# A change to a kernel

A Trainium2 kernel in Tile for eight cores. Each change is traced through the code before it is run; then its result is given, and at the end why.

## The inputs

From the reference program:

~~~python
D_MODEL = 1024
BATCH = 1
SEQ = 256
DEPTH = 2
N_MIXERS = 2
ALPHA = (2 * DEPTH) ** 0.25
BETA = (8 * DEPTH) ** -0.25
LN_EPS = 1e-5
N_A = (DEPTH + 1) // 2
N_B = DEPTH // 2
D_FF = 2816
ML_HEADS = 4
ML_DQK = D_MODEL // (2 * ML_HEADS)
ML_DV = D_MODEL // ML_HEADS
ML_QK = ML_HEADS * ML_DQK
ML_PROJ = 2 * ML_QK + 2 * D_MODEL + 4 * ML_HEADS
CHUNK = 64
HEAD_DIM = 64
N_Q_HEADS = D_MODEL // HEAD_DIM
N_KV_HEADS = 4
GROUP = N_Q_HEADS // N_KV_HEADS
WINDOW = 128
BLOCK = 128
AT_PROJ = (N_Q_HEADS + 2 * N_KV_HEADS) * HEAD_DIM
MASK_VALUE = -1e30
kernel_name = "hybrid_mlstm_swa_macaron_deepnorm"
_drawn_inputs = setup_float32
def setup_float32(seed: int = 0) -> dict:
    key = jax.random.key(0)
    ks = jax.random.split(key, 16)
    nrm = jax.random.normal
    x = nrm(ks[0], (BATCH, SEQ, D_MODEL), jnp.float32)
    ffn_w_in = nrm(ks[1], (DEPTH, 2, D_MODEL, 2 * D_FF), jnp.float32) * D_MODEL ** -0.5
    ffn_w_out = nrm(ks[2], (DEPTH, 2, D_FF, D_MODEL), jnp.float32) * (D_FF ** -0.5 * BETA)
    ln_g = 1.0 + 0.02 * nrm(ks[3], (DEPTH, 3, D_MODEL), jnp.float32)
    ln_b = 0.02 * nrm(ks[4], (DEPTH, 3, D_MODEL), jnp.float32)
    ml_w_in = nrm(ks[5], (N_A, D_MODEL, ML_PROJ), jnp.float32) * D_MODEL ** -0.5
    ml_w_in = ml_w_in.at[..., 2 * ML_QK:2 * ML_QK + D_MODEL].multiply(BETA)
    f_off = jnp.linspace(3.0, 6.0, ML_HEADS, dtype=jnp.float32)
    zero = jnp.zeros((ML_HEADS,), jnp.float32)
    gate_off = jnp.stack([zero, f_off, zero, f_off])
    ml_gate_b = (0.1 * nrm(ks[6], (N_A, 4, ML_HEADS), jnp.float32) + gate_off).reshape(N_A, 4 * ML_HEADS)
    ml_norm_g = 1.0 + 0.02 * nrm(ks[7], (N_A, D_MODEL), jnp.float32)
    ml_w_out = nrm(ks[8], (N_A, D_MODEL, D_MODEL), jnp.float32) * (D_MODEL ** -0.5 * BETA)
    at_w_in = nrm(ks[9], (N_B, D_MODEL, AT_PROJ), jnp.float32) * D_MODEL ** -0.5
    at_w_in = at_w_in.at[..., (N_Q_HEADS + N_KV_HEADS) * HEAD_DIM:].multiply(BETA)
    at_sink = 0.5 * nrm(ks[10], (N_B, N_Q_HEADS), jnp.float32)
    at_w_out = nrm(ks[11], (N_B, D_MODEL, D_MODEL), jnp.float32) * (D_MODEL ** -0.5 * BETA)
    return {"x": x, "ffn_w_in": ffn_w_in, "ffn_w_out": ffn_w_out, "ln_g": ln_g, "ln_b": ln_b,
            "ml_w_in": ml_w_in, "ml_gate_b": ml_gate_b, "ml_norm_g": ml_norm_g, "ml_w_out": ml_w_out,
            "at_w_in": at_w_in, "at_sink": at_sink, "at_w_out": at_w_out}
def setup_float32(seed=0):
    import zlib
    import numpy as np
    out = dict(_drawn_inputs(seed))
    spreads = {}
    factors = {'ml_norm_g': 27.101, 'at_sink': 22.947}
    for name, (base, spread) in spreads.items():
        noise = np.random.default_rng([zlib.crc32(name.encode()), seed]).standard_normal(out[name].shape)
        drawn = base * np.exp(spread * noise) if base else spread * noise
        out[name] = __import__('jax').numpy.asarray(drawn.astype(out[name].dtype))
    for name, factor in factors.items():
        out[name] = (out[name] * factor).astype(out[name].dtype)
    return out
def setup_inputs():
    return {k: jnp.asarray(v).astype(jnp.bfloat16) for k, v in setup_float32(0).items()}
~~~

## The kernel

This version passes the check below.

~~~python
import ml_dtypes
import numpy as np
import concourse.bass as bass
from concourse import mybir
BF = mybir.dt.bfloat16
F32 = mybir.dt.float32
ALU = mybir.AluOpType
ACTF = mybir.ActivationFunctionType
AX = mybir.AxisListType
G8 = [list(range(8))]
D, S, NC8, P = 1024, 256, 8, 128
FF, FS = 2816, 352
ALPHA = 4 ** 0.25
EPS = 1e-5
KT = [(0, 128), (128, 128), (256, 96)]
BIG = 1e30
def input_shard_spec():
    return {}
def _tables():
    i = np.arange(128)
    out = np.zeros((2, 128, 640), np.float32)
    for h in range(2):
        ua = (i[:, None] <= i[None, :]) if h == 1 else (i[:, None] >= i[None, :])
        ua = ua.astype(np.float32)
        t, s = i[:, None], i[None, :]
        own = -np.abs(t - s).astype(np.float32)
        if h == 0:
            d = 128 + s - t
            oth = np.where(d <= 128, -d, -BIG)
        else:
            d = 128 + t - s
            oth = np.where(d <= 128, -d, -BIG)
        out[h, :, 0:128] = ua
        out[h, :, 128:256] = ua.T
        out[h, :, 256:384] = own
        out[h, :, 384:512] = oth
        out[h, :, 512:640] = np.eye(128)
    sl = np.exp2(-8.0 * np.arange(1, 17) / 16).astype(np.float32).reshape(4, 1, 4)
    return out, np.ascontiguousarray(np.broadcast_to(sl, (4, 128, 4)))
def kernel(tc, ins, outs):
    from contextlib import ExitStack
    nc = tc.nc
    x, out = ins["x"], outs[0]
    w_in, w_out = ins["ffn_w_in"], ins["ffn_w_out"]
    pid = nc.partition_id()
    half = pid % 2
    oth = 1 - half
    head = pid // 2
    tabA, tabS = _tables()
    tabB = nc.inline_tensor(tabA[:, :, 0:256].astype(ml_dtypes.bfloat16), name="tab_b")
    tabA = nc.inline_tensor(tabA[:, :, 256:512].astype(ml_dtypes.bfloat16), name="tab_a")
    tabS = nc.inline_tensor(tabS, name="tab_s")
    tabI = nc.inline_tensor(np.eye(128).astype(ml_dtypes.bfloat16), name="tab_i")
    p_ = np.arange(128)
    tabM = nc.inline_tensor(np.concatenate([
        (p_[:, None] // 8 == p_[None, :] // 8) / D,
    ], 1).astype(ml_dtypes.bfloat16), name="tab_m")
    with ExitStack() as es:
        wp = es.enter_context(tc.sbuf_pool(name="wp", bufs=1))
        sp = es.enter_context(tc.sbuf_pool(name="sp", bufs=2))
        pp = es.enter_context(tc.psum_pool(name="pp", bufs=4))
        ps = es.enter_context(tc.psum_pool(name="ps", bufs=3))
        def T(shape, dt, name):
            return wp.tile(list(shape), dt, name=name)
        def PM(shape=(128, 512), dt=F32):
            return pp.tile(list(shape), dt, name="pm", tag="pm")
        def PS(shape=(128, 512), dt=F32):
            return ps.tile(list(shape), dt, name="pst", tag="pst")
        def W(shape, dt, tag, bufs=2):
            return sp.tile(list(shape), dt, name=tag, tag=tag, bufs=bufs)
        pw = es.enter_context(tc.psum_pool(name="pw", bufs=1))
        dm = pw.tile([128, 512], F32, name="dm")
        E_ = mybir.EngineType
        es.enter_context(tc.manual_schedule(engines={E_.PE, E_.Activation, E_.DVE, E_.Pool}))
        nc.scalar.preload_act_table_set("natural_log_exp_and_others")
        identb = T([128, 128], BF, "identb")
        xrow = T([128, 2, D], BF, "xrow")
        xv = x[0].rearrange("(a p) c -> p a c", p=128)
        nc.sync.dma_start(out=identb[:], in_=tabI[:, :])
        nc.scalar.dma_start(out=xrow[:, :, 0:512], in_=xv[:, :, 0:512])
        nc.sync.dma_start(out=xrow[:, :, 512:1024], in_=xv[:, :, 512:1024])
        def ffn_tiles():
            wf.append((W((128, 8, 2, FS), BF, "wi"), W((128, 3, D), BF, "wo")))
        def load_ffn0(engs):
            ffn_tiles()
            a, b = wf[0]
            src = w_in[0, 0].rearrange("(c p) (u f) -> p c u f", p=128, u=2)
            for c in range(8):
                engs[c % len(engs)].dma_start(out=a[:, c, :, :], in_=src[:, c, :, bass.ds(pid * FS, FS)])
            for i, (o, m) in enumerate(KT):
                engs[i % len(engs)].dma_start(out=b[0:m, i, :], in_=w_out[0, 0][bass.ds(pid * FS + o, m), :])
        def load_wi(f, qs, gate):
            a = wf[f][0]
            src = w_in[f // 2, f % 2].rearrange("(c p) (u f) -> p c u f", p=128, u=2)
            nc.gpsimd.tensor_copy(a[0:1, 4 * qs[0][0], qs[0][1], 0:1], gate)
            for q, u in qs:
                nc.sync.dma_start(out=a[:, 4 * q:4 * q + 4, u, :], in_=src[:, 4 * q:4 * q + 4, u, bass.ds(pid * FS, FS)])
        def load_wo(f, gate):
            b = wf[f][1]
            wsrc = w_out[f // 2, f % 2]
            nc.gpsimd.tensor_copy(b[0:1, 0, 0:1], gate)
            nc.sync.dma_start(out=b[:, 0:2, :], in_=wsrc[bass.ds(pid * FS, 256), :].rearrange("(c p) n -> p c n", p=128))
            nc.sync.dma_start(out=b[0:96, 2, :], in_=wsrc[bass.ds(pid * FS + 256, 96), :])
        QA, QB = ((0, 0), (0, 1)), ((1, 0), (1, 1))
        wf = []
        load_ffn0([nc.gpsimd, nc.sync])
        tab = T([128, 256], BF, "tab")
        tabU = T([128, 256], BF, "tabU")
        slp = T([128, 4], F32, "slp")
        mtab = T([128, 128], BF, "mtab")
        prm = T([128, 128], BF, "prm")
        nc.vector.memset(prm[:], 0.0)
        nc.sync.dma_start(out=prm[0:48, :], in_=ins["ln_g"][:, :, :].flatten().rearrange("(r q) -> r q", q=128))
        nc.sync.dma_start(out=prm[48:96, :], in_=ins["ln_b"][:, :, :].flatten().rearrange("(r q) -> r q", q=128))
        nc.sync.dma_start(out=prm[96:98, :], in_=ins["ml_norm_g"][:, :].rearrange("a (r q) -> (a r) q", q=128)[bass.ds(head * 2, 2), :])
        mlsrc = ins["ml_w_in"][0].rearrange("(c p) n -> p c n", p=128)
        mwq = T([128, 8, 128], BF, "mwq")
        mwk = T([128, 8, 128], BF, "mwk")
        mwv = T([128, 8, 256], BF, "mwv")
        mwg16 = T([128, 8, 16], BF, "mwg16")
        mwog = T([128, 8, 256], BF, "mwog")
        mwo = T([128, 2, D], BF, "mwo")
        gb16 = T([128, 16], BF, "gb16")
        snk = T([128, 4], BF, "snk")
        nc.sync.dma_start(out=mwg16[:], in_=mlsrc[:, :, 3072:3088])
        nc.sync.dma_start(out=gb16[:], in_=ins["ml_gate_b"][0:1, :].broadcast_to([128, 16]))
        nc.sync.dma_start(out=tabU[:], in_=tabB[bass.ds(half, 1), :, :].rearrange("a p c -> (a p) c"))
        nc.sync.dma_start(out=mwk[:], in_=mlsrc[:, :, bass.ds(head * 128 + 512, 128)])
        nc.sync.dma_start(out=mwq[:], in_=mlsrc[:, :, bass.ds(head * 128, 128)])
        for q in range(2):
            nc.sync.dma_start(out=mwv[:, 4 * q:4 * q + 4, :], in_=mlsrc[:, 4 * q:4 * q + 4, bass.ds(head * 256 + 1024, 256)])
        def load_ml2(gate):
            for t in (mwo[0:1, 0, 0:1], mwog[0:1, 0, 0:1]):
                nc.gpsimd.tensor_copy(t, gate)
            for q in range(2):
                nc.sync.dma_start(out=mwo[:, q, :], in_=ins["ml_w_out"][0, bass.ds(head * 256 + q * 128, 128), :])
            for q in range(2):
                nc.sync.dma_start(out=mwog[:, 4 * q:4 * q + 4, :], in_=mlsrc[:, 4 * q:4 * q + 4, bass.ds(head * 256 + 2048, 256)])
        def load_ml3(gate):
            for t in (slp[0:1, 0:1], snk[0:1, 0:1], tab[0:1, 0:1], mtab[0:1, 0:1]):
                nc.gpsimd.tensor_copy(t, gate)
            nc.sync.dma_start(out=slp[:], in_=tabS[bass.ds(head, 1), :, :].rearrange("a p c -> (a p) c"))
            nc.sync.dma_start(out=snk[:], in_=ins["at_sink"][0:1, bass.ds(head * 4, 4)].broadcast_to([128, 4]))
            nc.sync.dma_start(out=tab[:], in_=tabA[bass.ds(half, 1), :, :].rearrange("a p c -> (a p) c"))
            nc.sync.dma_start(out=mtab[:], in_=tabM[:, :])
        atsrc = ins["at_w_in"][0].rearrange("(c p) n -> p c n", p=128)
        awq = T([128, 8, 256], BF, "awq")
        awk = T([128, 8, 2, 64], BF, "awk")
        awv = T([128, 8, 64], BF, "awv")
        awo = T([128, 2, D], BF, "awo")
        dsl = T([128, 4, 2, 128], BF, "dsl")
        slh = T([128, 4], BF, "slh")
        slr = T([128, 4], F32, "slr")
        snkf = T([128, 4], F32, "snkf")
        nsnk = T([128, 4], F32, "nsnk")
        vz = T([128, 2, 2, 128], BF, "vz")
        def load_attn(gate):
            nc.gpsimd.tensor_copy(awq[0:1, 0, 0:1], gate)
            for q in range(2):
                nc.sync.dma_start(out=awq[:, 4 * q:4 * q + 4, :], in_=atsrc[:, 4 * q:4 * q + 4, bass.ds(head * 256, 256)])
        def load_akv(gate):
            nc.gpsimd.tensor_copy(awk[0:1, 0, 0, 0:1], gate)
            nc.sync.dma_start(out=awk[:, :, 0, :], in_=atsrc[:, :, bass.ds(head * 64 + 1024, 64)])
            nc.sync.dma_start(out=awv[:], in_=atsrc[:, :, bass.ds(head * 64 + 1280, 64)])
        def load_awo(gate):
            nc.gpsimd.tensor_copy(awo[0:1, 0, 0:1], gate)
            for q in range(2):
                nc.sync.dma_start(out=awo[:, q, :], in_=ins["at_w_out"][0, bass.ds(head * 256 + q * 128, 128), :])
        def prep_attn():
            nc.gpsimd.tensor_copy(slh[:], slp[:])
            nc.gpsimd.tensor_sub(slr[:], slp[:], slh[:])
            nc.gpsimd.tensor_copy(snkf[:], snk[:])
            nc.gpsimd.tensor_scalar(nsnk[:], snk[:], -1.0, None, ALU.mult)
            nc.gpsimd.memset(vz[:], 0.0)
            sh32 = W((128, 4), F32, "sh32", 1)
            nc.gpsimd.tensor_copy(sh32[:], slh[:])
            for g in range(4):
                nc.gpsimd.tensor_scalar(dsl[:, g, 0, :], identb[:], sh32[:, g:g + 1], None, ALU.mult)
                nc.gpsimd.tensor_scalar(dsl[:, g, 1, :], identb[:], slr[:, g:g + 1], None, ALU.mult)
        rvf = [[T([128, 8, 8, 16], BF, f"rv{f}{s}") for s in range(2)] for f in range(4)]
        rvm = [[T([128, 8, 8, 8], BF, f"rm{f}{s}") for s in range(2)] for f in range(2)]
        xg = [[T([128, 8, 8, 16], BF, f"xg{f}{s}") for s in range(2)] for f in range(5)]
        fa = [T([64, 8, 2, 128], BF, f"fa{s}") for s in range(2)]
        shared = [t[:] for grp in rvf + rvm + xg + [fa] for t in grp]
        cc = es.enter_context(tc.collective(replica_groups=G8, shared_outs=shared, sems=len(shared)))
        sem_of = {id(t): cc.sems[i] for i, t in enumerate(t for grp in rvf + rvm + xg + [fa] for t in grp)}
        def send(dst, src, **kw):
            sm = sem_of[id(dst)]
            n = cc.remote_dma_broadcast_einops(dst[:], src, remote_sem=sm, **kw)
            cc.wait_inc(sm, n, acquire=[dst[:]])
        warm0 = T([128, 512], BF, "warm0")
        nc.vector.memset(warm0[:], 0.0)
        for _ in range(4):
            nc.tensor.matmul(dm[:], warm0[:, 0:128], warm0[:], start=True, stop=True)
        xT0 = T([128, 8, 2, 128], BF, "xT0")
        for c in range(8):
            tp = PM((128, 2, 128), BF)
            for a in range(2):
                nc.tensor.transpose(tp[:, a, :], xrow[:, a, c * 128:(c + 1) * 128], identb[:])
            src = tp[:].rearrange("p h (r j) -> p h r j", j=8)
            dst = xT0[:, c].rearrange("p s (r h j) -> p h (s r) j", h=2, j=8)
            if c % 2 == 0:
                nc.vector.tensor_copy(dst, src)
            else:
                nc.scalar.copy(dst, src)
        onesb = T([128, 128], BF, "onesb")
        nc.vector.memset(onesb[:], 1.0 / D)
        epsln = T([128, 1], F32, "epsln")
        nc.vector.memset(epsln[:], EPS / (ALPHA * ALPHA))
        eps1 = T([128, 1], F32, "eps1")
        nc.vector.memset(eps1[:], EPS)
        one1 = T([128, 1], F32, "one1")
        nc.vector.memset(one1[:], 1.0)
        par = T([128, 128], F32, "par")
        gb5 = T([128, 2, 128], F32, "gb5")
        def last_norm_params():
            gp_ = PS((128, 2, 128))
            for k in range(2):
                sel = W((128, 16, 8), BF, "sel5")
                nc.scalar.copy(sel[:], identb[:, 40 + 48 * k:48 + 48 * k].unsqueeze(1).broadcast_to([128, 16, 8]))
                nc.tensor.matmul(gp_[:, k, :], sel[:].rearrange("p t c -> p (t c)"), prm[:], start=True, stop=True)
            nc.scalar.copy(gb5[:], gp_[:])
        def warm(src, n):
            f = 1
            for d in src.shape[1:]:
                f *= d
            v = src if f >= 512 else src.unsqueeze(1).broadcast_to([128, 512 // f] + list(src.shape[1:]))
            for _ in range(n):
                nc.tensor.matmul(dm[:, 0:512], identb[:], v, start=True, stop=True)
        ctr = [0]
        def evac(dst, src, scale):
            ctr[0] += 1
            if ctr[0] % 2:
                nc.vector.tensor_scalar(dst, src, scale, None, ALU.mult)
            else:
                nc.scalar.mul(dst, src, scale)
        def center_sum(w, m, act=False):
            a = W((128, 1), F32, "wmean", 6)
            j = W((128, D), BF, "wjunk")
            if act:
                nc.scalar.activation(j[0:m], w, ACTF.Copy, scale=1.0 / D, accum_out=a[0:m])
            else:
                nc.vector.tensor_scalar(j[0:m], w, 1.0 / D, 0.0, ALU.mult, ALU.add, accum_out=a[0:m])
            return w, a[0:m]
        def center_sub(wa, eng=None):
            (eng or nc.vector).tensor_scalar(wa[0], wa[0], wa[1], None, ALU.subtract)
        def center_w(w, m):
            center_sub(center_sum(w, m))
        def center_x(s, xo, dst=None):
            mp = PS((128, 1, 16))
            for c in range(8):
                nc.tensor.matmul(mp[:, 0, :], onesb[:], xo[:, c, :], start=(c == 0), stop=(c == 7))
            if dst is None:
                dst = W((128, 8, 16), BF, f"xc{s}")[:]
            nc.vector.tensor_sub(dst, xo[:], mp[:].broadcast_to([128, 8, 16]))
            return dst
        def ln_params(li):
            return (par[:, li * 8:li * 8 + 8].unsqueeze(2).broadcast_to([128, 8, 16]),
                    par[:, 48 + li * 8:56 + li * 8].unsqueeze(2).broadcast_to([128, 8, 16]))
        def ln_raw(li, s, xown, parts, res, wm=0):
            pool = PM if s else PS
            zp = pool((128, 8, 16))
            nc.tensor.matmul(zp[:], identb[:], xown, start=True, stop=False)
            for i, p in enumerate(parts):
                nc.tensor.matmul(zp[:], identb[:], p, start=False, stop=(i == len(parts) - 1))
            g, b = ln_params(li)
            sq = W((128, 8, 16), BF, f"sq{s}")
            nc.scalar.square(sq[:], zp[:])
            zb = W((128, 8, 16), BF, f"zb{s}")
            nc.vector.tensor_copy(zb[:], zp[:])
            yield
            st = pool((128, 2, 16))
            for k, v in enumerate((zb, sq)):
                for c in range(8):
                    nc.tensor.matmul(st[:, k, :], onesb[:], v[:, c, :], start=(c == 0), stop=(c == 7))
            if wm:
                warm(sq[:].rearrange("p c t -> p (c t)"), wm)
            mu = W((128, 1, 16), F32, f"mu{s}")
            nc.vector.tensor_copy(mu[:, 0, :], st[:, 0, :])
            m2 = W((128, 16), F32, f"m2{s}")
            nc.scalar.square(m2[:], st[:, 0, :])
            zc = W((128, 8, 16), F32, f"zc{s}")
            nc.vector.tensor_sub(zc[:], zp[:], mu[:].broadcast_to([128, 8, 16]))
            var = W((128, 16), F32, f"var{s}")
            nc.vector.tensor_sub(var[:], st[:, 1, :], m2[:])
            rs = W((128, 1, 16), F32, f"rs{s}")
            nc.scalar.activation(var[:], var[:], ACTF.Ln, bias=epsln[:])
            nc.scalar.activation(rs[:, 0, :], var[:], ACTF.Exp, scale=-0.5)
            nc.vector.tensor_mul(zc[:], zc[:], g)
            yield
            nc.vector.tensor_mul(zc[:], zc[:], rs[:].broadcast_to([128, 8, 16]))
            yield
            xo = T([128, 8, 16], BF, f"xo{li}{s}")
            nc.vector.tensor_add(xo[:], zc[:], b)
            res[s] = xo
        def ln_steps(li, s, xc, parts, res, wm=0):
            zp = PS((128, 8, 16))
            nc.tensor.matmul(zp[:], identb[:], xc, start=True, stop=False)
            for i, p in enumerate(parts):
                nc.tensor.matmul(zp[:], identb[:], p, start=False, stop=(i == len(parts) - 1))
            g, b = ln_params(li)
            sq = W((128, 8, 16), BF, f"sq{s}")
            nc.scalar.square(sq[:], zp[:])
            zc = W((128, 8, 16), F32, f"zc{s}")
            nc.vector.tensor_mul(zc[:], zp[:], g)
            yield
            st = PS((128, 16))
            for c in range(8):
                nc.tensor.matmul(st[:], onesb[:], sq[:, c, :], start=(c == 0), stop=(c == 7))
            if wm:
                warm(sq[:].rearrange("p c t -> p (c t)"), wm)
            var = W((128, 16), F32, f"var{s}")
            rs = W((128, 1, 16), F32, f"rs{s}")
            nc.scalar.activation(var[:], st[:], ACTF.Ln, bias=epsln[:])
            nc.scalar.activation(rs[:, 0, :], var[:], ACTF.Exp, scale=-0.5)
            yield
            nc.vector.tensor_mul(zc[:], zc[:], rs[:].broadcast_to([128, 8, 16]))
            yield
            xo = T([128, 8, 16], BF, f"xo{li}{s}")
            nc.vector.tensor_add(xo[:], zc[:], b)
            res[s] = xo
        def last_ln(s, xown, parts):
            zt = PS((128, 128))
            for i, p in enumerate([xown] + parts):
                nc.tensor.matmul(zt[:], p, identb[:], start=(i == 0), stop=(i == len(parts)))
            sq = W((128, 128), F32, f"sqt{s}")
            sv = W((128, 1), BF, f"svt{s}")
            with nc.allow_low_precision(reason="the sum is rounded once, when it is written"):
                nc.scalar.activation(sq[:], zt[:], ACTF.Square, accum_out=sv[:])
            zg = W((128, 128), F32, f"zgt{s}")
            nc.vector.tensor_mul(zg[:], zt[:], gb5[:, 0, :])
            yield
            st = PS((128, 1))
            nc.tensor.matmul(st[:], mtab[:], sv[:], start=True, stop=True)
            rs = W((128, 1), F32, f"rst{s}")
            nc.scalar.activation(rs[:], st[:], ACTF.Ln, bias=epsln[:])
            nc.scalar.activation(rs[:], rs[:], ACTF.Exp, scale=-0.5)
            xt = W((128, 128), BF, f"xt{s}")
            nc.vector.scalar_tensor_tensor(xt[:], zg[:], rs[:], gb5[:, 1, :], ALU.mult, ALU.add)
            yield xt
        def sum_ln2(li, gi, xown, parts, wm, steps, order):
            res = {}
            its = [steps(li, s, xown[s], parts[s], res, wm[s]) for s in range(2)]
            left = [4, 4]
            for s in order:
                next(its[s], None)
                left[s] -= 1
                if left[s] == 0:
                    gather(gi, s, res[s])
            return [res[0], res[1]]
        def glu_a(m, g, u, dve=True):
            n = g.shape[-1]
            sg = W((128, 128), F32, "sg", 4)
            gu = W((128, 128), F32, "gu", 4)
            sv = sg[0:m, 0:n]
            nc.scalar.activation(sv, g, ACTF.Exp, scale=-1.0)
            if dve:
                nc.vector.tensor_copy(gu[0:m, 0:n], u)
                nc.vector.tensor_mul(gu[0:m, 0:n], gu[0:m, 0:n], g)
            nc.scalar.activation(sv, sv, ACTF.Ln, bias=one1[0:m, :])
            nc.scalar.activation(sv, sv, ACTF.Exp, scale=-1.0)
            return sv, gu[0:m, 0:n], u, g
        def glu_d(hT, i, m, sg, dve=True):
            nc.vector.tensor_mul(hT[0:m, i, :], sg[0], sg[1])
        sent = {}
        def down_steps(f, s, hrhs, yp=None):
            b = wf[f][1]
            if yp is None:
                yp = [PM((128, 4, 128)) for _ in range(2)]
            for i, (o, m) in enumerate(KT):
                for dc in range(8):
                    nc.tensor.matmul(yp[dc // 4][:, dc % 4, :], b[0:m, i, dc * 128:(dc + 1) * 128], hrhs(i, m),
                                     start=(i == 0 and dc % 4 == 0), stop=(i == 2), skip_group_check=True)
                if i < 2:
                    yield i
            ys = W((128, 8, 8, 16), BF, f"ys{s}")
            sent[(f, s)] = ys[0:1, 0, 0, 0:1]
            for q in range(2):
                dst = (ys[:].rearrange("p s c t -> p (s c t)").rearrange("p (s t c) -> p c s t", s=8, c=8)[:, q * 4:q * 4 + 4] if f == 3 else
                       ys[:, :, q * 4:q * 4 + 4, :].rearrange("p s c t -> p c s t"))
                evac(dst, yp[q][:].rearrange("p c (s t) -> p c s t", s=8), 0.5 / ALPHA)
            send(rvf[f][s], ys[:], rearrange="R p S c t -> S p R c t")
        def ffn_down(f, s, hrhs, yp=None, fill=None):
            for i in down_steps(f, s, hrhs, yp):
                if fill is not None:
                    warm(fill(i), 1)
        def up_mm(f, s, xs, i, mid=None):
            a = wf[f][0]
            o, m = KT[i]
            gu = PM((128, 2, 128))
            for u in range(2):
                for c in range(8):
                    nc.tensor.matmul(gu[0:m, u, :], a[:, c, u, o:o + m], xs[:, :, c, :], start=(c == 0), stop=(c == 7))
                if u == 0 and mid is not None:
                    mid()
            return m, gu[0:m, 0, :], gu[0:m, 1, :]
        def gather(gi, s, xo):
            send(xg[gi][s], xo[:], repeat="R p c t -> S p R c t")
        def ffn(f, li, gi, xown, after, pre=None, last=False, hooks={}, xc=None):
            hs = [W((128, 3, 128), BF, f"hT{s}") for s in range(2)]
            d0, d1 = (down_steps(f, s, lambda i, m, s=s: hs[s][0:m, i, :]) for s in range(2))
            def mm(s, i, mid=None):
                return up_mm(f, s, xg[gi][s], i, mid)
            xc = list(xc or [])
            def glu(s, i, gu):
                glu_d(hs[s], i, gu[0], glu_a(*gu))
                if (s, i) in hooks:
                    hooks[(s, i)]()
            def run(steps):
                for _ in steps:
                    pass
            glu(0, 0, mm(0, 0))
            if not last and not xc:
                xc.append(center_x(0, xown[0]))
            if pre is not None:
                next(pre)
            glu(0, 1, mm(0, 1, None if pre is None else lambda: xown.append(next(pre))))
            glu(0, 2, mm(0, 2))
            if not last and len(xc) < 2:
                xc.append(center_x(1, xown[1]))
            if pre is not None:
                next(d0)
                next(d0)
            gu = mm(1, 0)
            if pre is None:
                glu(1, 0, gu)
            run(d0)
            if pre is not None:
                glu(1, 0, gu)
            for i in (1, 2):
                glu(1, i, mm(1, i))
            if last:
                lasts = [last_ln(s, xown[s][:], [rvf[f][s][:, r].rearrange("p a b -> p (a b)") for r in range(8)]) for s in range(2)]
                next(d1)
                next(lasts[0])
                run(d1)
                after(0, next(lasts[0]))
                next(lasts[1])
                after(1, next(lasts[1]))
                return None, None
            res = {}
            r0, r1 = (ln_steps(li, s, xc[s], [rvf[f][s][:, r] for r in range(8)], res) for s in range(2))
            if pre is not None:
                next(d1)
                next(r0)
                run(d1)
            else:
                next(r0)
                next(d1)
            run(r0)
            after(0, res[0])
            run(d1)
            warm(hs[1][:, 0:2, :].rearrange("p a t -> p (a t)"), 4 if pre is None else 2)
            def tail():
                next(r1)
                yield
                run(r1)
                after(1, res[1])
                yield res[1]
            return [res[0]], tail()
        a0 = wf[0][0]
        gus = [PM((128, 2, 256)) for _ in range(3)]
        hT0 = T([128, 3, 256], BF, "hT0")
        def up0(c, i):
            o, m = KT[i]
            for u in range(2):
                nc.tensor.matmul(gus[i][0:m, u, :], a0[:, c, u, o:o + m], xT0[:, c].rearrange("p s t -> p (s t)"),
                                 start=(c == 0 and u == 0), stop=(c == 7), skip_group_check=True)
        for c in range(5):
            for i in range(3):
                up0(c, i)
        sgs = []
        for i in range(3):
            for c in range(5, 8):
                up0(c, i)
            m = KT[i][1]
            sg = T([128, 256], F32, f"sg0{i}")[0:m, :]
            gu = T([128, 256], F32, f"gu0{i}")[0:m, :]
            gp0, up_ = gus[i][0:m, 0, :], gus[i][0:m, 1, :]
            sgs.append((sg, gu, one1[0:m, :]))
            def mul0(k):
                nc.vector.tensor_mul(hT0[0:KT[k][1], k, :], sgs[k][0], sgs[k][1])
            nc.scalar.activation(sg, gp0, ACTF.Exp, scale=-1.0)
            if i > 0:
                nc.scalar.activation(sgs[i - 1][0], sgs[i - 1][0], ACTF.Exp, scale=-1.0)
            nc.scalar.activation(sg, sg, ACTF.Ln, bias=sgs[i][2])
            nc.vector.tensor_copy(gu, up_)
            if i > 0:
                mul0(i - 1)
            nc.vector.tensor_mul(gu, gu, gp0)
            if i == 2:
                nc.scalar.activation(sg, sg, ACTF.Exp, scale=-1.0)
                mul0(2)
        ds = [down_steps(0, s, lambda i, m, s=s: hT0[0:m, i, s * 128:(s + 1) * 128], yp)
              for s, yp in enumerate(([PM((128, 4, 128)), PS((128, 4, 128))], [PS((128, 4, 128)), PS((128, 4, 128))]))]
        for i in range(3):
            for d in ds:
                next(d, None)
        load_ml2(sent[(0, 1)])
        uA, uB = tabU[:, 0:128], tabU[:, 128:256]
        nU = T([128, 3, 128], BF, "nU")
        nc.gpsimd.memset(nU[:, 0, :], -1.0)
        nc.gpsimd.tensor_scalar(nU[:, 1:3, :].rearrange("p a t -> p (a t)"), tabU[:], -1.0, None, ALU.mult)
        mskA = T([128, 128], BF, "mskA")
        mskB = T([128, 128], BF, "mskB")
        nc.gpsimd.tensor_scalar(mskA[:], uB, -1.0, BIG, ALU.add, ALU.mult)
        nc.gpsimd.tensor_scalar(mskB[:], uA, -1.0, BIG, ALU.add, ALU.mult)
        wgt = T([128, 8, 4], BF, "wgt")
        gb4 = T([128, 4], BF, "gb4")
        gwv = mwg16[:].rearrange("p c (d f h) -> p c d f h", d=2, f=2)
        gbv = gb16[:].rearrange("p (d f h) -> p d f h", d=2, f=2)
        for col, (dd, fi) in enumerate(((oth, 1), (half, 1), (oth, 0), (half, 0))):
            nc.gpsimd.tensor_copy(wgt[:, :, col:col + 1], gwv[:, :, bass.ds(dd, 1), fi, bass.ds(head, 1)].rearrange("p c a b -> p c (a b)"))
            nc.gpsimd.tensor_scalar(gb4[:, col:col + 1], gbv[:, bass.ds(dd, 1), fi, bass.ds(head, 1)].rearrange("p a b -> p (a b)"),
                                    D / 128.0, None, ALU.mult)
        pt = PM((128, 128), BF)
        nc.tensor.transpose(pt[:], prm[:], identb[:])
        nc.vector.tensor_copy(par[:], pt[:])
        warm(hT0[:, 0:2, :].rearrange("p a t -> p (a t)"), 3)
        xo = sum_ln2(0, 0, [xT0[:, :, s, bass.ds(pid * 16, 16)] for s in range(2)],
                     [[rvf[0][s][:, r] for r in range(8)] for s in range(2)], (0, 6), ln_raw, (0, 1, 0, 1, 0, 0, 1, 1))
        warm(xo[1][:].rearrange("p c t -> p (c t)"), 3)
        gt0 = xo[1][0:1, 0, 0:1]
        ffn_tiles()
        load_wo(1, gt0)
        load_wi(1, QA + QB, gt0)
        ffn_tiles()
        load_wo(2, gt0)
        load_ml3(gt0)
        cw1 = center_sum(mwo[:, 1, :], 128)
        cw0 = center_sum(mwo[:, 0, :], 128, True)
        center_sub(cw1)
        center_sub(cw0, nc.gpsimd)
        xN = T([128, 8, 2, 2, 64], BF, "xN")
        def repack(gi, s):
            for w, hh in enumerate((half, oth)):
                nc.vector.tensor_copy(xN[:, :, w, s, :].rearrange("p c (r j) -> p c r j", j=8),
                                      xg[gi][s][:, :, :, bass.ds(hh * 8, 8)].rearrange("p r c j -> p c r j"))
        def xnat(c, w):
            return xN[:, c, w].rearrange("p s t -> p (s t)")
        def kproj(w, kT, s, pool=PM):
            kp = pool((128, 2, 64))
            for h in range(2):
                for c in range(8):
                    nc.tensor.matmul(kp[:, h, :], w(c), xN[:, c, h, s, :], start=(c == 0), stop=(c == 7))
            nc.scalar.copy(kT[:, :, s, :], kp[:])
        def qproj(w, qT, s, scale=None, pool=PM, act=False):
            qp = pool((128, 64))
            for c in range(8):
                nc.tensor.matmul(qp[:], w(c), xN[:, c, 0, s, :], start=(c == 0), stop=(c == 7))
            o = qT[:, s * 64:(s + 1) * 64]
            if scale is None:
                (nc.scalar.copy if act else nc.vector.tensor_copy)(o, qp[:])
            else:
                nc.vector.tensor_scalar(o, qp[:], scale, None, ALU.mult)
        def out_proj(mi, oT, w, li, xown, gi, idle=None):
            for s in range(2):
                ym = W((128, 8, 8, 8), BF, f"ym{s}")
                for q in range(2):
                    yp = PM((128, 4, 64))
                    for e in range(4):
                        dc = q * 4 + e
                        for k in range(2):
                            nc.tensor.matmul(yp[:, e, :], w[:, k, dc * 128:(dc + 1) * 128], oT[k][:, s * 64:(s + 1) * 64], start=(k == 0), stop=(k == 1))
                    evac(ym[:, :, q * 4:q * 4 + 4, :].rearrange("p s c t -> p c s t"),
                         yp[:].rearrange("p c (s t) -> p c s t", s=8), 1.0 / ALPHA)
                send(rvm[mi][s], ym[:], rearrange="R p S c t -> S p R c t")
            xc = [center_x(s, xown[s]) for s in range(2)]
            if idle is not None:
                idle()
            if mi == 0:
                warm(ym[:].rearrange("p s c t -> p (s c t)"), 1)
            rr = [rvm[mi][s][:].rearrange("p (e h) c t -> p e c h t", h=2) for s in range(2)]
            res = sum_ln2(li, gi, xc, [[rr[s][:, e] for e in range(4)] for s in range(2)], (2, 3), ln_steps, (0, 1, 0, 1, 0, 0, 1, 1))
            return res
        def mlstm(gi, xown):
            kT = T([128, 2, 2, 64], BF, "mkT")
            qT = T([128, 128], BF, "mqT")
            repack(gi, 0)
            repack(gi, 1)
            kproj(lambda c: mwk[:, c, :], kT, 0)
            qproj(lambda c: mwq[:, c, :], qT, 0)
            gt = PS((128, 2, 4))
            for w in range(2):
                nc.tensor.matmul(gt[:, w, :], onesb[:], gb4[:], start=True, stop=False)
                for c in range(8):
                    nc.tensor.matmul(gt[:, w, :], xnat(c, w), wgt[:, c, :], start=False, stop=(c == 7))
            vsb = T([128, 2, 256], BF, "vsb")
            vps = [None, None]
            def vproj(w, cs):
                if cs[0] == 0:
                    vps[w] = PM((128, 256))
                for c in cs:
                    nc.tensor.matmul(vps[w][:], xnat(c, w), mwv[:, c, :], start=(c == 0), stop=(c == 7))
            ab = W((128, 2, 2), F32, "ab", 1)
            ih = W((128, 2, 2, 2), BF, "ih", 1)
            nc.scalar.activation(ab[:], gt[:, :, 0:2], ACTF.Abs)
            nc.scalar.activation(ab[:], ab[:], ACTF.Exp, scale=-1.0)
            nc.scalar.activation(ab[:], ab[:], ACTF.Ln, bias=one1[:])
            lf = W((128, 2, 2), F32, "lf", 1)
            lh = W((128, 2, 2, 2), BF, "lh", 1)
            nc.vector.tensor_copy(ih[:, 0], gt[:, :, 2:4])
            nc.vector.tensor_sub(ih[:, 1], gt[:, :, 2:4], ih[:, 0])
            nc.vector.scalar_tensor_tensor(lf[:], gt[:, :, 0:2], 0.0, ab[:], ALU.min, ALU.subtract)
            nc.vector.tensor_copy(lh[:, 0], lf[:])
            nc.vector.tensor_sub(lh[:, 1], lf[:], lh[:, 0])
            kproj(lambda c: mwk[:, c, :], kT, 1)
            b = wf[1][1]
            cws = [center_sum(b[:, 0, :], 128, True)]
            vproj(0, (0, 1))
            apA = PM((128, 2, 128))
            apB = PS((128, 128))
            def bc(col):
                return col.broadcast_to([128, 128])
            nc.tensor.matmul(apA[:, 0, :], identb[:], mskA[:], start=True, stop=False, skip_group_check=True)
            nc.tensor.matmul(apB[:], identb[:], mskB[:], start=True, stop=False, skip_group_check=True)
            for j in range(2):
                nc.tensor.matmul(apA[:, 0, :], bc(ih[:, j, 0, 0:1]), identb[:], start=False, stop=False, skip_group_check=True)
                nc.tensor.matmul(apA[:, 1, :], bc(ih[:, j, 1, 0:1]), identb[:], start=False, stop=False, skip_group_check=True)
                nc.tensor.matmul(apB[:], bc(ih[:, j, 0, 1:2]), identb[:], start=False, stop=False, skip_group_check=True)
            for j in range(2):
                nc.tensor.matmul(apA[:], bc(lh[:, j, 1, 0:1]), nU[:, 0:2, :], start=False, stop=False, skip_group_check=True)
                nc.tensor.matmul(apA[:, 0, :], bc(lh[:, j, 0, 0:1]), nU[:, 1, :], start=False, stop=(j == 1), skip_group_check=True)
            for j in range(2):
                nc.tensor.matmul(apB[:], bc(lh[:, j, 0, 1:2]), nU[:, 2, :], start=False, stop=(j == 1), skip_group_check=True)
            gc = PS((128, 2))
            for j in range(2):
                nc.tensor.matmul(gc[:, 0:1], nU[:, 1, :], lh[:, j, 0, 0:1], start=(j == 0), stop=False, skip_group_check=True)
                nc.tensor.matmul(gc[:, 0:1], nU[:, 0, :], lh[:, j, 1, 0:1], start=False, stop=False, skip_group_check=True)
                nc.tensor.matmul(gc[:, 1:2], nU[:, 2, :], lh[:, j, 0, 1:2], start=False, stop=(j == 1), skip_group_check=True)
            qproj(lambda c: mwq[:, c, :], qT, 1, act=True)
            vproj(0, (2, 3))
            sps = PM((128, 2, 128))
            nc.tensor.matmul(sps[:], qT[:], kT[:].rearrange("p w s t -> p (w s t)"), start=True, stop=True)
            vproj(0, (4, 5, 6, 7))
            vproj(1, tuple(range(6)))
            cm = W((128, 2), F32, "cm", 1)
            ncm = W((128, 2), F32, "ncm", 1)
            dA = W((128, 3, 128), F32, "dA", 1)
            pm_ = W((128, 3, 128), BF, "pmat", 1)
            den = W((128, 2), F32, "den", 1)
            sc = 128 ** -0.5
            em = W((128, 2), F32, "em", 1)
            nc.vector.tensor_reduce(cm[:, 0:1], apA[:], axis=AX.XY, op=ALU.max)
            nc.vector.tensor_reduce(cm[:, 1:2], apB[:], axis=AX.X, op=ALU.max)
            nc.vector.tensor_scalar(ncm[:, 0:1], cm[:, 0:1], 0.0, -1.0, ALU.max, ALU.mult)
            nc.scalar.activation(dA[:, 0:2, :], apA[:], ACTF.Exp, bias=ncm[:, 0:1])
            nc.vector.tensor_scalar(ncm[:, 1:2], cm[:, 1:2], 0.0, -1.0, ALU.max, ALU.mult)
            nc.scalar.activation(dA[:, 2, :], apB[:], ACTF.Exp, bias=ncm[:, 1:2])
            nc.vector.tensor_add(em[:], ncm[:], gc[:])
            nc.scalar.activation(em[:], em[:], ACTF.Exp)
            nc.vector.scalar_tensor_tensor(pm_[:, 0:2, :], sps[:], sc, dA[:, 0:2, :], ALU.mult, ALU.mult, accum_out=den[:, 0:1])
            nc.vector.scalar_tensor_tensor(pm_[:, 2, :], sps[:, 0, :], sc, dA[:, 2, :], ALU.mult, ALU.mult, accum_out=den[:, 1:2])
            nc.scalar.copy(vsb[:, 0, :], vps[0][:])
            ptp = PM((128, 3, 128), BF)
            for k in range(3):
                nc.tensor.transpose(ptp[:, k, :], pm_[:, k, :], identb[:])
            vproj(1, (6, 7))
            nc.scalar.copy(vsb[:, 1, :], vps[1][:])
            op_ = [PS((128, 128)) for _ in range(2)]
            def oproj(h, cs):
                for c in cs:
                    nc.tensor.matmul(op_[h][:], xnat(c, 0), mwog[:, c, h * 128:(h + 1) * 128], start=(c == 0), stop=(c == 7))
            oproj(0, range(4))
            pts = W((128, 3, 128), BF, "pts", 1)
            nc.vector.tensor_copy(pts[:], ptp[:])
            nc.vector.scalar_tensor_tensor(em[:], den[:], -1.0, em[:], ALU.mult, ALU.max)
            nc.vector.tensor_max(den[:], den[:], em[:])
            nc.vector.reciprocal(den[:], den[:])
            hp = [PM((128, 256)) for _ in range(2)]
            nc.tensor.matmul(hp[1][:], pts[:, 2, :], vsb[:, 0, :], start=True, stop=True)
            nc.tensor.matmul(hp[0][:], pts[:, 0, :], vsb[:, 0, :], start=True, stop=False)
            nc.tensor.matmul(hp[0][:], pts[:, 1, :], vsb[:, 1, :], start=False, stop=True)
            oproj(0, range(4, 8))
            oproj(1, range(8))
            hs = W((128, 256), F32, "hs", 1)
            nc.scalar.activation(hs[:], hp[1][:], ACTF.Copy, scale=den[:, 1:2])
            nc.vector.scalar_tensor_tensor(hs[:], hp[0][:], den[:, 0:1], hs[:], ALU.mult, ALU.add)
            bs = W((128, 6), F32, "bs", 1)
            mv = W((128, 2), F32, "mv", 1)
            nc.vector.bn_stats(bs[:], hs[:])
            nc.vector.bn_aggr(mv[:], bs[:])
            sig = [W((128, 128), F32, f"sig{h}", 1) for h in range(2)]
            rs = W((128, 1), F32, "mrs", 1)
            nc.scalar.activation(sig[0][:], op_[0][:], ACTF.Exp, scale=-1.0)
            nc.scalar.activation(sig[0][:], sig[0][:], ACTF.Ln, bias=one1[:])
            nc.scalar.activation(sig[1][:], op_[1][:], ACTF.Exp, scale=-1.0)
            nc.scalar.activation(sig[0][:], sig[0][:], ACTF.Exp, scale=-1.0)
            nc.scalar.activation(sig[1][:], sig[1][:], ACTF.Ln, bias=one1[:])
            nc.scalar.activation(rs[:], mv[:, 1:2], ACTF.Ln, bias=eps1[:])
            nc.scalar.activation(sig[1][:], sig[1][:], ACTF.Exp, scale=-1.0)
            nc.scalar.activation(rs[:], rs[:], ACTF.Exp, scale=-0.5)
            warm(vsb[:].rearrange("p a n -> p (a n)"), 6)
            ob = [W((128, 128), BF, f"ob{h}", 1) for h in range(2)]
            for h in range(2):
                nc.vector.scalar_tensor_tensor(sig[h][:], hs[:, h * 128:(h + 1) * 128], mv[:, 0:1], sig[h][:], ALU.subtract, ALU.mult)
            for h in range(2):
                nc.vector.tensor_scalar(ob[h][:], sig[h][:], rs[:], None, ALU.mult)
            oT = []
            for k in range(2):
                otp = PM((128, 128), BF)
                nc.tensor.transpose(otp[:], ob[k][:], identb[:])
                oT.append(W((128, 128), BF, f"oT{k}"))
                if k == 0:
                    nc.vector.tensor_scalar(oT[k][:], otp[:], par[:, 96:97], None, ALU.mult)
                else:
                    nc.scalar.activation(oT[k][:], otp[:], ACTF.Copy, scale=par[:, 97:98])
            def idle():
                cws.append(center_sum(b[:, 1, :], 128, True))
                cws.append(center_sum(b[0:96, 2, :], 96))
                for i in (0, 2, 1):
                    center_sub(cws[i])
            return out_proj(0, oT, mwo, 1, xown, gi + 1, idle)
        def attn(gi, xown, pre):
            kT = T([128, 2, 2, 64], BF, "akT")
            qT = [W((128, 128), BF, f"aqT{k}", 1) for k in range(2)]
            def proj(s):
                kproj(lambda c: awk[:, c, :, :], kT, s, PS)
                for k in range(2):
                    qproj(lambda c: awq[:, c, k * 128:(k + 1) * 128], qT[k], s, 0.125, PS)
            next(pre)
            xown.append(next(pre))
            repack(gi, 0)
            sps = []
            for g in range(4):
                sps.append(PM((128, 256)))
                for j in range(2):
                    nc.tensor.matmul(sps[g][:], dsl[:, g, j, :], tab[:], start=(j == 0), stop=False, skip_group_check=True)
            proj(0)
            warm(xown[0][:].rearrange("p c t -> p (c t)"), 3)
            repack(gi, 1)
            load_wi(3, QA + QB, xg[gi][1][0:1, 0, 0, 0:1])
            proj(1)
            kf = kT[:].rearrange("p w s t -> p (w s t)")
            for g in range(4):
                b0 = (g % 2) * 64
                nc.tensor.matmul(sps[g][:], qT[g // 2][b0:b0 + 64, :], kf[b0:b0 + 64], start=False, stop=True, skip_group_check=True)
            vp = PS((128, 2, 64))
            for w in range(2):
                for c in range(8):
                    nc.tensor.matmul(vp[:, w, :], xnat(c, w), awv[:, c, :], start=(c == 0), stop=(c == 7))
            pb = [W((128, 256), BF, f"pb{g}", 1) for g in range(4)]
            nm = W((128, 4), F32, "nm", 1)
            mx = W((128, 4), F32, "mx", 1)
            den = W((128, 4), F32, "aden", 1)
            xw = xN[:, 0:2].rearrange("p c w s t -> p (c w s t)")
            warm(xw, 3)
            def mred(g):
                nc.vector.tensor_reduce(mx[:, g:g + 1], sps[g][:], axis=AX.X, op=ALU.max)
            def mneg(g):
                nc.vector.scalar_tensor_tensor(nm[:, g:g + 1], mx[:, g:g + 1], -1.0, nsnk[:, g:g + 1], ALU.mult, ALU.min)
                nc.scalar.activation(pb[g][:], sps[g][:], ACTF.Exp, bias=nm[:, g:g + 1], accum_out=den[:, g:g + 1])
            mred(0)
            mred(1)
            mneg(0)
            mred(2)
            mneg(1)
            mred(3)
            mneg(2)
            mneg(3)
            es_ = W((128, 4), F32, "es", 1)
            nc.vector.tensor_add(es_[:], snkf[:], nm[:])
            nc.vector.tensor_copy(vz[:].rearrange("p w v (b n) -> p w (v b) n", b=2)[:, :, 0::3, :],
                                  vp[:].unsqueeze(2).broadcast_to([128, 2, 2, 64]))
            nc.scalar.activation(es_[:], es_[:], ACTF.Exp)
            pts = [W((128, 4, 128), BF, f"apts{j}", 1) for j in range(2)]
            for j in range(2):
                ptp = PM((128, 4, 128), BF)
                for g in range(2):
                    for k in range(2):
                        nc.tensor.transpose(ptp[:, 2 * g + k, :], pb[2 * j + g][:, k * 128:(k + 1) * 128], identb[:])
                if j == 0:
                    warm(xw, 1)
                else:
                    nc.vector.tensor_add(den[:], den[:], es_[:])
                    rdn = W((128, 4), BF, "rdn", 1)
                    with nc.allow_low_precision(reason="a factor of a product that is rounded alike"):
                        nc.vector.reciprocal(rdn[:], den[:])
                nc.vector.tensor_copy(pts[j][:], ptp[:])
            oT = []
            ots = []
            rbp = PS((128, 2, 128))
            rbs = W((128, 2, 128), F32, "rbs", 1)
            for k in range(2):
                ots.append(PS((128, 128)))
                for v in range(2):
                    for w in range(2):
                        nc.tensor.matmul(ots[k][:], vz[:, w, v, :], pts[k][:, 2 * v + w, :], start=(v == 0 and w == 0), stop=(v == 1 and w == 1))
                if k == 0:
                    for q in range(2):
                        for v in range(2):
                            nc.tensor.matmul(rbp[64 * v:64 * v + 64, q, :], rdn[:, 2 * q + v:2 * q + v + 1].broadcast_to([128, 64]), identb[:], start=True, stop=True)
                    nc.scalar.copy(rbs[:], rbp[:])
            warm(xw, 1)
            for k in range(2):
                oT.append(W((128, 128), BF, f"oT{k}"))
                nc.vector.tensor_mul(oT[k][:], ots[k][:], rbs[:, k, :])
            def idle():
                last_norm_params()
                center_w(wf[3][1][0:96, 2, :], 96)
            return out_proj(1, oT, awo, 4, xown, gi + 1, idle)
        xo = mlstm(0, xo)
        load_awo(xo[1][0:1, 0, 0:1])
        load_wi(2, QA, xo[1][0:1, 0, 0:1])
        cws = [center_sum(wf[2][1][0:m, i, :], m, i < 2) for i, (o, m) in enumerate(KT)]
        for i in (2, 0, 1):
            center_sub(cws[i])
        prep_attn()
        xo, tail = ffn(1, 2, 1, xo, lambda s, t: gather(2, s, t), hooks={
            (1, 2): lambda: load_wi(2, QB, sent[(1, 0)])})
        cws = [center_sum(awo[:, i, :], 128, i == 0) for i in range(2)]
        center_sub(cws[1])
        center_sub(cws[0])
        load_akv(sent[(1, 1)])
        tail2 = tail
        def tail2w():
            next(tail2)
            yield
            r = next(tail2)
            load_attn(r[0:1, 0, 0:1])
            yield r
        ffn_tiles()
        xo, tail = ffn(2, 3, 2, xo, lambda s, t: gather(3, s, t), tail2w(), hooks={(1, 2): lambda: load_wo(3, sent[(2, 0)])})
        nc.scalar.copy(awk[:, :, 1, :], awk[:, :, 0, :])
        xo = attn(3, xo, tail)
        xp = [T([128, 128], BF, f"xp{s}") for s in range(2)]
        for s in range(2):
            center_x(s, xo[s], xp[s][:].rearrange("p (t c) -> p c t", c=8))
        cws = [center_sum(wf[3][1][:, i, :], 128, i == 0) for i in range(2)]
        center_sub(cws[1])
        center_sub(cws[0])
        ov = out[0].rearrange("(h s r j) (c q) -> s h (j c) r q", h=2, s=2, j=8, q=256)
        def finish(s, xt):
            if s == 1:
                nc.vector.tensor_copy(fa[0][0:1, 0, 0, 0:1], fa[0][0:1, 0, 0, 0:1])
                nc.vector.tensor_copy(fa[0][32:33, 0, 0, 0:1], fa[0][32:33, 0, 0, 0:1])
            send(fa[s], xt[:], repeat="R (p u) q -> S p R u q", sizes={"u": 2})
            for s, h in ((0, 0), (0, 1), (1, 0), (1, 1)) if s else ():
                (nc.scalar if h else nc.sync).dma_start(out=ov[s, h], in_=fa[s][h * 32:(h + 1) * 32].rearrange("p r u q -> p r (u q)"))
        ffn(3, 5, 4, xp, finish, None, True)
~~~

## The check

Each version is built for the chip and then run in the instruction-level simulator with its race detector on. The run must end, and the outputs must be finite and agree with the reference within bounds. A version can fail by a data race, a semaphore race, a deadlock, NaN or inf, wrong values, a read of memory that it has not written, or a refusal by the build. The simulator fills memory that was never written with NaN and refuses most reads of bytes that still belong to an earlier tile. Tile gives a tile its slot at its first write; tiles of one tag take their slots in the order in which the code first writes them, while other ready work may be reordered; a deadlock over slots is found when the kernel is built.

## Change 1, to the kernel above

~~~diff
--- before.py
+++ after.py
@@ -311,8 +311,7 @@
                 warm(sq[:].rearrange("p c t -> p (c t)"), wm)
             var = W((128, 16), F32, f"var{s}")
             rs = W((128, 1, 16), F32, f"rs{s}")
-            nc.scalar.activation(var[:], st[:], ACTF.Ln, bias=epsln[:])
-            nc.scalar.activation(rs[:, 0, :], var[:], ACTF.Exp, scale=-0.5)
+            nc.gpsimd.tensor_scalar(rs[:, 0, :], st[:], EPS / (ALPHA * ALPHA), -0.5, ALU.add, ALU.pow)
             yield
             nc.vector.tensor_mul(zc[:], zc[:], rs[:].broadcast_to([128, 8, 16]))
             yield
~~~

### Trace

1. The diff has one hunk, inside `ln_steps`. Two ScalarE activations, Ln of `st[:]` with `bias=epsln[:]` into `var`, then Exp with scale -0.5 into `rs[:, 0, :]`, become one instruction: `nc.gpsimd.tensor_scalar(rs[:, 0, :], st[:], EPS / (ALPHA * ALPHA), -0.5, ALU.add, ALU.pow)`. Buffers touched: `st` (tag "pst", pool `ps`, bufs=3), `rs` (tag `rs{s}`, pool `sp`, SBUF), and `var` (tag `var{s}`), which keeps its `W(...)` call but loses its write and read here. No semaphore, shape or index changes.

2. Arithmetic first. The old pair gives exp(-0.5 * ln(st + eps)), with `epsln` memset to `EPS / (ALPHA * ALPHA)`. The new form gives (st + EPS/ALPHA²)^(-0.5) with the same constant. ALPHA² is 4^0.5 = 2, so the constant is 5e-6 in both. `st` is a mean of squares, from `onesb` at 1/D, so it is not negative and the base is positive. The values agree; no NaN comes from here.

3. Shapes. `rs` is (128, 1, 16), so `rs[:, 0, :]` is [128, 16]; `st = PS((128, 16))` is [128, 16] F32. Output and input match, both fp32.

4. Where does each operand live? `rs = W(...)` comes from `sp`, an `sbuf_pool`, so the output is in SBUF. `st = PS((128, 16))` goes through `ps.tile(...)`, and `ps = es.enter_context(tc.psum_pool(name="ps", bufs=3))`. So `st` is PSUM, as it must be, being the output of `nc.tensor.matmul(st[:], onesb[:], sq[:, c, :], ...)`.

5. May the engine of the new instruction read it? The instruction is issued on `nc.gpsimd`, by name, so no automatic engine choice moves it elsewhere; `manual_schedule` is entered with `E_.Pool` in its set, which concerns order and not which engine is named. The Trainium skill's page on PSUM states that GpSimd can neither read nor write PSUM, and that an operation there with a PSUM operand fails the verifier of the compiler back end. The first input is exactly such an operand. That is a rule on the operand, found at build, independent of schedule.

6. Does the kernel contain any other Pool instruction with a PSUM operand that would suggest a path? Beside the `nc.gpsimd` DMA loads of `load_ffn0` and the broadcasts in `send` (no PSUM operand), the Pool instructions in print are `tensor_copy(..., gate)` with gates from `sent`, `xo` or `xg` (all SBUF), `prep_attn` on `slh`, `slr`, `slp`, `snk`, `snkf`, `nsnk`, `vz`, `dsl`, `identb`, `sh32` (SBUF), those that fill `nU`, `mskA`, `mskB`, `wgt`, `gb4` (SBUF), and `center_sub(cw0, nc.gpsimd)` on `mwo` (SBUF). None reads a tile from `PM` or `PS`. The new one is the only such access.

7. Is the changed line actually traced? `ln_steps` is passed to `sum_ln2` by `out_proj` (layers 1 and 4) and used directly in `ffn` for `li` 2 and 3 when `last` is false. With s in 0 and 1 that makes eight instances, all built unconditionally. The first is met in `out_proj(0, ...)` inside `mlstm(0, xo)`. Layer 0 uses `ln_raw`, which keeps its own Ln/Exp pair, and layer 5 uses `last_ln`; neither removes the eight.

8. The dropped writer of `var`. After the hunk, `var` in `ln_steps` is allocated and never written or read. Slots are given at the first write, so an unwritten tile takes none by that rule. Tag `var{s}` is still written and read by `ln_raw` for layer 0, within its own body. No stale read follows: `zc` is multiplied by `rs`, and `rs` is written by the new instruction.

9. Ordering, if the build let it through. `rs` is read by `nc.vector.tensor_mul(zc[:], zc[:], rs[:].broadcast_to(...))`, a tracked dependency between Pool and DVE. `st` would be released after the Pool read. No cycle is visible, since Pool's `tensor_copy` gates wait on earlier products: `load_wi(2, QB, sent[(1, 0)])` comes from an `ffn` hook earlier in code, before `ln_steps` of that `ffn` is stepped. Nothing here would fail before the refusal.

10. Weighing up. The arithmetic is equivalent, the shapes fit and the orphaned `var` is harmless. The fault is the PSUM operand `st[:]` on GpSimd: it is certain on every schedule and lies in instructions that are always traced, and it is met when the kernel is built, ahead of any simulated run. The forecast is a refusal by the build.

Verdict before the run: the build refuses it (chance of passing: 3 in 100).

### Result

The version was refused by the build.

~~~text
AssertionError: tensor_scalar on nc.gpsimd: op0=add and op1=pow must each be one of bypass, add, subtract, mult, max, min, is_equal, is_gt, is_ge, is_le, is_lt, the Pool engine's TENSOR_SCALAR op set (neuron-cc: NCC_IXCG966 "Instruction engine check failed (Pool)"; a bit-vector op pair is a Vector-engine-only form there, NCC_IBIR766). not_equal and the bit-vector ops run on nc.vector.tensor_scalar; divide, pow, mod and abs_max on neither engine's tensor_scalar
~~~

## Why change 1 failed

Another version passed the same check. Against the failing version (the hunks that bear on the fault; 6 others are left out):

~~~diff
--- before.py
+++ after.py
@@ -311,7 +314,8 @@
                 warm(sq[:].rearrange("p c t -> p (c t)"), wm)
             var = W((128, 16), F32, f"var{s}")
             rs = W((128, 1, 16), F32, f"rs{s}")
-            nc.gpsimd.tensor_scalar(rs[:, 0, :], st[:], EPS / (ALPHA * ALPHA), -0.5, ALU.add, ALU.pow)
+            nc.scalar.activation(var[:], st[:], ACTF.Ln, bias=epsln[:])
+            nc.scalar.activation(rs[:, 0, :], var[:], ACTF.Exp, scale=-0.5)
             yield
             nc.vector.tensor_mul(zc[:], zc[:], rs[:].broadcast_to([128, 8, 16]))
             yield
~~~

The message names the op pair, not the operand. The changed line `nc.gpsimd.tensor_scalar(rs[:, 0, :], st[:], EPS / (ALPHA * ALPHA), -0.5, ALU.add, ALU.pow)` asks the Pool engine for add followed by pow. The builder's assertion lists eleven ops that each of op0 and op1 must belong to: `add` is among them, `pow` is not. The message adds that pow runs on neither engine's `tensor_scalar`, so the op, not only the choice of engine, is refused.

The same line breaks a second rule. `st = PS((128, 16))` is a PSUM tile, and the PSUM skill page says GpSimd cannot access PSUM and that the verifier rejects such an operand. This build stopped at the op check; whether the builder would then also refuse the operand is not run.

The deciding rule comes from the message. The repair's hunk in `ln_steps` puts back `nc.scalar.activation(var[:], st[:], ACTF.Ln, bias=epsln[:])` and the `ACTF.Exp` with `scale=-0.5`. That removes both pow and the Pool read of PSUM, so it is a cure and not a silenced check.

On a chip. The build refuses this version, so no program exists and nothing reaches a chip.

The trace in hindsight. The outcome was right, but the reported cause was missed: step 5 rested the refusal on the PSUM operand, a real fault by the skill page but not the one reported. Step 2 checked pow only as arithmetic, and no step asked whether Pool's `tensor_scalar` has it.

False: step 10, "The fault is the PSUM operand `st[:]` on GpSimd"; the build reported op1=pow. Step 10's words "the shapes fit and the orphaned `var` is harmless" are true; its error was to take the operand as the sole fault, when the instruction held two.

Step 7's eight instances hold: layers 1, 2, 3 and 4, two each. The second ground, the PSUM operand, stands in the failing line alone; the passing version reads `st` on ScalarE. The result does not settle whether the builder would refuse it by itself.

To carry over. When a change moves an instruction to another engine or gives it new ALU ops, check the op pair against that engine's set for that instruction as well as the memory of each operand; one line can break both rules.
